# A change to a kernel

A Trainium2 kernel in raw Bass. Each change is traced through the code before it is run; then its result is given, and at the end why.

## The inputs

From the reference program:

~~~python
D_MODEL = 1024
BATCH = 1
SEQ = 512
DEPTH = 2
HEAD_DIM = 64
MLA_HEADS = 8
MLA_NOPE = 64
MLA_ROPE = 32
MLA_V = 64
MLA_Q_LORA = 384
MLA_KV_LORA = 256
ROPE_THETA = 10000.0
SWA_HEADS = 8
SWA_KV_HEADS = 2
SWA_WINDOW = 128
REL_BUCKETS = 32
REL_MAX_DIST = 128
FOX_HEADS = 16
D_FF = 4 * D_MODEL
D_PLE = 256
BLOCK_Q = 128
DN_ALPHA = (2 * DEPTH) ** 0.25
DN_BETA = (8 * DEPTH) ** -0.25
NORM_EPS = 1e-5
NEG_INF = -1e30
N_EVEN = (DEPTH + 1) // 2
N_ODD = DEPTH // 2
EVEN_SPLIT = (MLA_Q_LORA, MLA_KV_LORA, MLA_ROPE, SWA_HEADS * HEAD_DIM,
              SWA_KV_HEADS * HEAD_DIM, SWA_KV_HEADS * HEAD_DIM)
EVEN_IN = MLA_Q_LORA + MLA_KV_LORA + MLA_ROPE + (SWA_HEADS + 2 * SWA_KV_HEADS) * HEAD_DIM
EVEN_MIX = MLA_HEADS * MLA_V + SWA_HEADS * HEAD_DIM
ODD_SPLIT = (FOX_HEADS * HEAD_DIM, FOX_HEADS * HEAD_DIM, FOX_HEADS * HEAD_DIM, FOX_HEADS)
ODD_IN = 3 * FOX_HEADS * HEAD_DIM + FOX_HEADS
ODD_MIX = FOX_HEADS * HEAD_DIM
DEPTH_2 = 1
GLA_HEADS = 4
GLA_DK = 64
def setup_inputs(seed=0):
    out = dict(first_inputs(seed))
    for name, value in second_inputs(seed + 1).items():
        if name != "x":
            out[name + "_2"] = value
    return out
def setup_inputs(seed=0):
    import zlib
    import numpy as np
    out = dict(_drawn_inputs(seed))
    spreads = {}
    factors = {'ev_q_norm': 8.0,
     'ev_kv_norm': 8.0,
     'ev_sinks': 32.602,
     'ple_b_gate': 7.487,
     'b_gate_2': 8.0,
     'gla_norm_g_2': 7.882,
     'norm2_g_2': 4.797,
     'norm_f_g_2': 22.575,
     'rel_bias': 3.003}
    for name, (base, spread) in spreads.items():
        noise = np.random.default_rng([zlib.crc32(name.encode()), seed]).standard_normal(out[name].shape)
        drawn = base * np.exp(spread * noise) if base else spread * noise
        out[name] = __import__('jax').numpy.asarray(drawn.astype(out[name].dtype))
    for name, factor in factors.items():
        out[name] = (out[name] * factor).astype(out[name].dtype)
    return out
~~~

## The kernel

This version passes the check below. Parts that the changes do not touch are left out, as marked.

~~~python
from contextlib import ExitStack
import numpy as np
import concourse.bass as bass
from concourse import mybir
F32 = mybir.dt.float32
F32R = mybir.dt.float32r
ALU = mybir.AluOpType
ACT = mybir.ActivationFunctionType
P = 128
S = 512
T = S // P
D = 1024
KD = D // P
UNIT = 512
CHUNK = 2 * UNIT
RAW = 4
WS = 2
# ... lines 18 to 21 left out
HD = 64
MLA_H, SWA_H, FOX_H = 8, 8, 16
ROPE = 32
MLA_SCALE = (HD + ROPE) ** -0.5
Q_LORA, KV_LORA = 384, 256
# ... lines 27 to 38 left out
FIRST, CHUNKS = {}, 0
for _name, _n in STAGES:
    FIRST[_name] = CHUNKS
# ... lines 42 to 52 left out
E_FIRST = 6
E_FOX = 12
FOX0 = 16
# ... lines 56 to 78 left out
class Order:
    def __init__(self, engine, sem):
        self.engine, self.sem, self.n, self.extra = engine, sem, 0, 0
# ... lines 82 to 85 left out
    def mark(self, instruction):
        self.n += 1
        instruction.then_inc(self.sem, 1)
# ... lines 89 to 104 left out
def program(nc, d, out):
    ctx = ExitStack()
    with ctx:
        def sb(name, shape, dt=F32, at=ctx):
            return at.enter_context(nc.sbuf_tensor(name, shape, dt))
        def sem(name):
            return ctx.enter_context(nc.semaphore(name))
        X = sb("X", [P, T, D])
        XTH = sb("XTH", [P, KD, S], F32R)
        XTL = sb("XTL", [P, KD, S], F32R)
        RW = sb("RW", [P, RAW, CHUNK])
        WH = sb("WH", [P, WS, CHUNK], F32R)
        WL = sb("WL", [P, WS, CHUNK], F32R)
# ... lines 118 to 125 left out
        GAINS = sb("GAINS", [P, 7, KD])
# ... lines 127 to 130 left out
        RSTD = sb("RSTD", [P, T])
        MN = sb("MN", [P, 4, T])
        SM = sb("SM", [P, 4, T])
        ES = sb("ES", [P, 4, T])
        NB = sb("NB", [P, 4, T])
        PS = ctx.enter_context(nc.psum_tensor("PS", [P, 8, S], F32))
        PSF = PS[:, :, :].rearrange("p b n -> p (b n)")
        TRI = MASKROW[:, S - P:S]
        prepare = ExitStack()
        XS = sb("XS", [P, KD, S], at=prepare)
        CQ = sb("CQ", [P, T, Q_LORA + KV_LORA], at=prepare)
        CTH = sb("CTH", [P, 5, S], F32R, at=prepare)
        CTL = sb("CTL", [P, 5, S], F32R, at=prepare)
        ROT = sb("ROT", [P, 4, S], at=prepare)
        ONEHOT = sb("ONEHOT", [BUCKETS + 1, 3 * P], at=prepare)
        REL = sb("REL", [BUCKETS + 1, SWA_H], at=prepare)
        ROPET = sb("ROPET", [P, S], at=prepare)
        prepare.close()
        gates = ExitStack()
        STEPS = sb("STEPS", [P, 7 * P], at=gates)
        SWR = sb("SWR", [P, KD, RANK], at=gates)
        SWH = sb("SWH", [P, KD, P], F32R, at=gates)
# ... lines 153 to 158 left out
        gates.close()
        attend = ExitStack()
# ... lines 161 to 168 left out
        first = ExitStack()
        PB1 = sb("PB1", [P, 3, 1280], at=first)
        QM = sb("QM", [P, MLA_H, S], at=first)
        KMH = sb("KMH", [P, MLA_H, S], F32R, at=first)
        VM = sb("VM", [P, T, 512], at=first)
# ... lines 174 to 270 left out
        chunk_used = sem("chunk_used")
# ... lines 272 to 286 left out
        evac = sem("evacuated")
# ... lines 288 to 290 left out
        lat_turned = sem("latent_turned")
        lat_hi = sem("latent_hi")
        lat_lo = sem("latent_lo")
        k_rotated = sem("k_rotated")
        k_turned_hi = sem("k_rotated_hi")
# ... lines 296 to 301 stand in the diff
        vstaged = sem("values_staged")
        scored = sem("scored")
        masked = sem("masked")
        sunk = sem("sinks_exp")
        biased = sem("exp_biases")
        expd = sem("exponentials")
        summed = sem("exp_sums")
        normed = sem("normalised")
        last_normed = sem("last_normalised")
# ... lines 311 to 364 left out
        ve_own = sem("ve_own")
# ... lines 366 to 399 left out
        def _(pool):
            own = Order(pool, pool_own)
            def cut(i, j):
                pool.wait_ge(landed[j % RAW], 16 * (j // RAW + 1) + 16 * i)
                if j >= WS:
                    pool.wait_ge(chunk_used, j - WS + 1 + RAW * i)
                pool.sem_inc(hi_split, 1)
                pool.tensor_scalar(WH[:, j % WS, :], RW[:, j % RAW, :], 1.0, 1.0,
                                   ALU.mult, ALU.mult).then_inc(hi_split, 1)
                pool.wait_ge(hi_split, 2 * (j + 1) + 2 * RAW * i)
                pool.tensor_tensor(WL[:, j % WS, :], RW[:, j % RAW, :], WH[:, j % WS, :].bitcast(F32),
                                   ALU.subtract).then_inc(lo_split, 1)
            def stage(hi, lo, src, done):
                own(pool.tensor_scalar(hi, src, 1.0, 1.0, ALU.mult, ALU.mult))
                pool.tensor_tensor(lo, src, hi.bitcast(F32), ALU.subtract).then_inc(done, 1)
            def stage_mla(h):
                s = h % 2
                stage(AQH[0:96, s, :], AQL[0:96, s, :], QM[0:96, h, :], staged)
# ... lines 418 to 424 left out
            def normalise(h):
                kind, s = kind_of(h), h % prob_slots(h)
                pool.wait_ge(summed, h + 1)
                at = (WINDOW_AT + [896]) if kind == "swa" else (CAUSAL_AT + [1280])
                for i in range(T - 1 if kind == "mla" else T):
                    p = probs(h)[:, at[i]:at[i + 1]]
                    x = pool.tensor_scalar(p, p, SM[:, s, i:i + 1], 1.0, ALU.mult, ALU.mult)
                x.then_inc(normed, 1)
            own(pool.memset(ONE[:, :], 1.0))
            for j in range(RAW):
                cut(0, j)
            over_chunks(pool, RAW, FIRST["out0"], cut)
# ... lines 437 to 448 stand in the diff
                    pool.wait_ge(scored, 4 * (h - 1))
                    if h == 4:
                        pool.wait_ge(evac, E_FIRST)
                    stage_mla(h)
                elif h % 2 == 0 and h < FOX0:
# ... lines 454 to 456 left out
                    else:
                        stage_queries(h // 2 % 2, QS[:, (h - MLA_H) // 2, :])
                normalise(s + 1)
                p = (s + 1) // 2
                if s % 2 and p < 6:
# ... lines 462 to 467 stand in the diff
            stage(AQH[:, 0, :], AQL[:, 0, :], QF[:, 0, :], staged)
            cut(0, c + 3)
            stage(AKH[:, 0, :], AKL[:, 0, :], KF[:, 0, :], staged)
            cut(0, c + 4)
            stage(AQH[:, 1, :], AQL[:, 1, :], QF[:, 1, :], staged)
            cut(0, c + 5)
            stage(AKH[:, 1, :], AKL[:, 1, :], KF[:, 1, :], staged)
            cut(0, c + 6)
            pool.wait_ge(evac, E_FOX - 1)
            stage_values(0, VF[:, :, 0:P])
            cut(0, c + 7)
            cut(0, c + 8)
            normalise(FOX0)
            for s in range(15):
                if s % 2 == 0 and s + 4 < FOX_H:
                    n = (s + 4) // 2
                    pool.wait_ge(scored, 4 * (FOX0 + s + 2))
                    stage_pair(n % 2, QF[:, n, :], KF[:, n, :])
                if s % 2:
                    n = (s + 1) // 2
                    if n >= 2:
                        pool.wait_ge(o_ready, FOX0 + 2 * n - 2)
# ... lines 490 to 493 left out
        def _(pe):
            def mm(o, a, b, start, stop):
                return pe.matmul(o, a, b, start=start, stop=stop)
            def occupy(bank, n):
                for _ in range(n):
                    mm(PS[:, bank, :].rearrange("p (t n) -> p t n", t=T), IDLE[:, :],
                       IDLE[:, :].unsqueeze(1).to_broadcast([P, T, P]), True, True)
            def mm3(o, ah, al, bh, bl, start, stop):
                mm(o, ah, bh, start, False)
                mm(o, ah, bl, False, False)
                return mm(o, al, bh, False, stop)
# ... lines 505 to 507 left out
            def features(c, bank, r=0, new=0, freed=None, steps=None):
                columns, k_tiles = (0, P, 2 * P, 3 * P), KD
                for k in range(k_tiles):
                    cc, u = c + k // 2, UNIT * (k % 2)
# ... lines 512 to 521 left out
                    if k % 2:
                        x.then_inc(chunk_used, 1)
# ... lines 524 to 526 left out
            def tokens(c, bank, h=XTH, l=XTL, k_tiles=KD, new=0, steps=None, freed=None):
                for k in range(k_tiles):
                    cc, u = c + k // 2, UNIT * (k % 2)
                    if new:
                        pe.wait_ge(xt_ready, KD * (new - 1) + k + 1)
                    if k % 2 == 0:
                        chunk(cc)
                    for t in range(T):
                        if freed is not None and k == 0:
                            pe.wait_ge(emb_z, freed + t + 1)
                        ts = slice(t * P, (t + 1) * P)
                        w = slice(u, u + UNIT)
                        x = mm3(PS[:, bank + t, :], h[:, k, ts], l[:, k, ts],
                                WH[:, cc % WS, w], WL[:, cc % WS, w], k == 0, k == k_tiles - 1)
                    if k % 2:
                        x.then_inc(chunk_used, 1)
                        if steps:
                            for step, t in steps[k // 2]:
                                step(t)
            def wide(c, r, h, l, first, order=(0, 1, 2, 3), late=None):
# ... lines 547 to 551 left out
                x.then_inc(chunk_used, 1)
            def wide_tile(t, c, h, l, first, last):
                ts = slice(t * P, (t + 1) * P)
# ... lines 555 to 559 left out
            def wide_end(c, a, b, parts_ready=None):
# ... lines 561 to 565 left out
                for t in range(T):
# ... lines 567 to 581 left out
                    x.then_inc(*((tile_done, 1) if t < T - 1 else (chunk_used, 2)))
# ... lines 583 to 587 left out
            def qk(h):
                kind, s = kind_of(h), item_slot(h)
                if h:
                    pe.wait_ge(staged, staged_count(h))
                else:
                    pe.wait_ge(first_staged, 1)
                    pe.wait_ge(keys_lo, 4)
                if h:
                    pe.wait_ge(masked, 4 * h)
                a = 0 if kind == "mla" else HD * (h % 2)
                rows = slice(a, a + (96 if kind == "mla" else HD))
                for step, (i, _) in enumerate(block_order(kind)):
                    k0 = max(0, i - 1) * P if kind == "swa" else 0
                    n = (i + 1) * P - k0
                    bank, col = (WINDOW_S if kind == "swa" else CAUSAL_S)[i]
                    q = slice(i * P, (i + 1) * P)
                    o = PS[:, bank, col:col + n]
                    if kind == "mla":
                        kh, kl = KMH[rows, h, 0:n], key_lo(h)[rows, 0, 0:n]
                    else:
                        kh, kl = AKH[rows, s, k0:k0 + n], AKL[rows, s, k0:k0 + n]
                    x = mm3(o, AQH[rows, s, q], AQL[rows, s, q], kh, kl, True, kind != "fox")
                    if kind != "fox":
                        x.then_inc(scored, 1)
                    elif step % 2:
                        for j, _ in CAUSAL_ORDER[step - 1:step + 1]:
                            bank, col = CAUSAL_S[j]
                            diagonal = slice(col + j * P, col + (j + 1) * P)
                            x = mm(PS[:, bank, diagonal], IDENT_R[:, :], TRI_R[:, :], False, True)
                            x.then_inc(scored, 1)
# ... lines 618 to 632 left out
            def pv(h):
# ... lines 634 to 639 left out
                if window:
                    for kb in (0, 2, 1, 3):
                        n = min(2, T - kb) * P
                        p = slice(WINDOW_T[kb], WINDOW_T[kb] + n)
                        x = mm3(PS[:, bank, kb * P:kb * P + n], AVH[:, v, kb, :], AVL[:, v, kb, :],
                                PTH[:, s, p], PTL[:, s, p], kb == 0, kb == 3)
                else:
                    for kb in range(T):
                        n = S - kb * P
                        p = slice(CAUSAL_T[kb], CAUSAL_T[kb] + n)
                        x = mm3(PS[:, bank, kb * P:S], AVH[:, v, kb, :], AVL[:, v, kb, :],
                                PTH[:, s, p], PTL[:, s, p], kb == 0, kb == 3)
                x.then_inc(o_ready, 1)
            def attend(first):
# ... lines 654 to 671 stand in the diff
                        pv(h - 1)
                pv(last)
            def boundary(b, embed=None):
                add, kind, n = BOUND[b]
                if kind and not add:
                    pe.wait_ge(emb_z, 16)
                    occupy(4, 18)
                for t in range(T):
                    if kind and add and t >= 2:
                        if kind == "rms":
                            pe.wait_ge(var_ready, 4 * n + t + 1)
                            occupy(2 * t, 8 if t == 2 else 2)
                        elif not embed or t == 2:
                            pe.wait_ge(yt_copied, 5 * b + 1)
                            occupy(0, 7 if t == 2 else 2)
                    elif not kind and t == T - 1:
                        occupy(2 * t, 5)
                    if kind and t < T - 1:
                        pe.wait_ge(centred, 3 * n + t + 1)
                    elif kind:
# ... lines 692 to 742 left out
            def embed_tile(c, layer, half, t):
# ... lines 744 to 749 left out
                ts = slice(t * P, (t + 1) * P)
# ... lines 751 to 755 left out
                if t == T - 1:
                    pe.wait_ge(emb_tile, 8 * layer + 4 * half + 4)
                    pe.sem_inc(chunk_used, 1)
# ... lines 759 to 763 left out
            def biases(n):
                pe.wait_ge(evac, 1)
# ... lines 766 to 777 left out
            for k in range(KD):
                cc, u = c + k // 2, UNIT * (k % 2)
# ... lines 780 to 782 left out
                for t in range(T):
                    ts = slice(t * P, (t + 1) * P)
# ... lines 785 to 789 left out
                if k % 2:
                    x.then_inc(chunk_used, 1)
            c = FIRST["ckv"]
            for k in range(KD):
                cc, u = c + k // 2, UNIT * (k % 2)
                if k % 2 == 0:
                    chunk(cc)
                for t in range(T):
                    if k == 0 and t == 3:
                        pe.wait_ge(evac, 1)
                    ts = slice(t * P, (t + 1) * P)
# ... lines 801 to 805 left out
                if k % 2:
                    x.then_inc(chunk_used, 1)
# ... lines 808 to 811 left out
            for k in range(KD):
                cc, u = c + k // 2, UNIT * (k % 2)
                if k % 2 == 0:
                    chunk(cc)
                for m in range(4):
                    if k == 0 and m == 3:
                        pe.wait_ge(evac, 2)
                    w = slice(u + P * m, u + P * (m + 1))
                    x = mm3(PS[:, (6 + m) % 8, :], WH[:, cc % WS, w], WL[:, cc % WS, w],
                            XTH[:, k, :], XTL[:, k, :], k == 0, k == KD - 1)
                if k % 2:
                    x.then_inc(chunk_used, 1)
            pe.wait_ge(evac, 2)
            pe.wait_ge(lat_normed, 1)
            for n, f in enumerate(LATENTS):
                if n == 4:
                    pe.wait_ge(evac, 3)
# ... lines 829 to 831 left out
            pe.wait_ge(lat_lo, 2)
            chunk(FIRST["kn"])
            for k in range(2):
                for m in range(4):
                    w = slice(UNIT * k + P * m, UNIT * k + P * (m + 1))
# ... lines 837 to 866 stand in the diff
                boundary(b)
                hidden(FIRST[name_up], groups, g0, b + 2)
                down(FIRST[name_down], k_tiles, groups, g0, k0)
            block_end(0, "out0", "up0", "down0", 8, 0, 32, 0)
            boundary(1, lambda t: embed_tile(FIRST["ple0"], 0, 0, t))
# ... lines 872 to 875 left out
            def forget_logits(_):
                pe.wait_ge(evac, 7)
                pe.wait_ge(gates_z, 1)
                for k in range(KD):
                    x = mm3(PS[:, 0, :], SWH[:, k, :], SWL[:, k, :], XTH[:, k, :], XTL[:, k, :],
# ... lines 881 to 888 left out
            def forget_sums(_):
                pe.wait_ge(evac, 8)
# ... lines 891 to 905 left out
            pe.wait_ge(evac, 9)
            tokens(chunk0 + 16, 0)
            pe.wait_ge(evac, 10)
            def first_scores(h):
                pe.wait_ge(evac, E_FOX - 1)
# ... lines 911 to 919 left out
            def low_rank(_):
                pe.wait_ge(evac, 13)
# ... lines 922 to 935 left out
            pe.wait_ge(evac, 14)
# ... lines 937 to 1008 left out
        def _(ve):
            own = Order(ve, ve_own)
            M, A, SUB, MAX, MIN = ALU.mult, ALU.add, ALU.subtract, ALU.max, ALU.min
            def spread(ap, n, at=1):
                shape = list(ap.shape)
                return ap.unsqueeze(at).to_broadcast(shape[:at] + [n] + shape[at:])
# ... lines 1015 to 1017 left out
            for j in range(4):
                w = slice(2 * j, 2 * j + 2)
                ve.wait_ge(xt_hi, j + 1)
                ve.tensor_tensor(XTL[:, w, :], XS[:, w, :], XTH[:, w, :].bitcast(F32), SUB).then_inc(xt_ready, 2)
# ... lines 1022 to 1025 left out
            ve.tensor_scalar(NSINK[:, :], SINK[:, :], -1.0, None, M).then_inc(consts_made, 1)
            ve.wait_ge(chunk_used, FIRST["ckv"])
            ve.tensor_copy(KS[:, :], PS[:, 0, :])
            ve.tensor_copy(CQ[:, :, 0:Q_LORA], PS[:, 4:8, 0:Q_LORA]).then_inc(evac, 1)
            ve.wait_ge(evac, 1)
            for t in range(T):
                ve.bn_stats(CBN[:, t, :], CQ[:, t, 0:Q_LORA])
            for n in range(4):
                ve.wait_ge(bias_made, n + 1)
                ve.tensor_scalar(QM[:, 2 * n:2 * n + 2, 0:3 * P], PS[:, 6:8, 0:3 * P], -1.0, None,
                                 M).then_inc(bias_out, 1)
            ve.wait_ge(chunk_used, FIRST["qs"])
            rope_k, rope_s = ROPET[HD:96, :], ROPET[96:P, :]
# ... lines 1039 to 1041 left out
            ve.tensor_copy(CQ[:, :, Q_LORA:], PS[:, 1:5, 0:KV_LORA]).then_inc(evac, 1)
            ve.wait_ge(evac, 2)
            ve.tensor_tensor(ROT[HD:96, 2, :], ROT[HD:96, 0, :], ROT[HD:96, 1, :], A).then_inc(k_rotated, 1)
# ... lines 1045 to 1050 left out
            own(ve.tensor_tensor(CMV[:, :, 0], CMV[:, :, 0], CMV[:, :, 0], M))
            ve.tensor_tensor(CMV[:, :, 1], CMV[:, :, 0], CMV[:, :, 1], A).then_inc(lat_sq, 1)
            ve.wait_ge(lat_std, 1)
            own(ve.reciprocal(CRS[:, :], CSTD[:, :]))
            for j in range(8):
                w = slice(0, Q_LORA) if j < T else slice(Q_LORA, Q_LORA + KV_LORA)
                x = ve.tensor_scalar(CQ[:, j % T, w], CQ[:, j % T, w], CRS[:, j:j + 1], None, M)
            x.then_inc(lat_normed, 1)
            ve.wait_ge(chunk_used, FIRST["kn"])
            ve.tensor_scalar(QS[:, 2:4, :], PS[:, 0:2, :], -HD ** -0.5, None, M)
            ve.tensor_scalar(QS[:, 0:2, :], PS[:, 6:8, :], -HD ** -0.5, None, M).then_inc(evac, 1)
            for n, f in enumerate(LATENTS):
                ve.wait_ge(lat_hi, n + 1)
                ve.scalar_tensor_tensor(CTL[:, f, :], PS[:, 2 + n, :], GAIN[:, f:f + 1],
                                        CTH[:, f, :].bitcast(F32), M, SUB).then_inc(lat_lo, 1)
            ve.wait_ge(k_turned_hi, 1)
            ve.tensor_tensor(key_lo(0)[HD:96, 0, :], ROT[HD:96, 2, :], KMH[HD:96, 0, :].bitcast(F32),
                             SUB).then_inc(k_turned_lo, 1)
            for e in range(2):
                ve.wait_ge(plain_out, 2 + e)
                for m in range(0, T, 2):
                    h = 2 * m + e
                    ve.tensor_tensor(key_lo(h, 3)[0:HD, 0::2, :], PS[HD * e:HD * (e + 1), m:m + 2, :],
# ... lines 1074 to 1100 stand in the diff
                if kind == "swa":
                    ve.wait_ge(sunk, h - 7)
                    own(ve.tensor_tensor(SM[:, s, :], SM[:, s, :], ES[:, s, :], A))
                ve.reciprocal(SM[:, s, :], SM[:, s, :]).then_inc(summed, 1)
            def mask(h):
                kind, s = kind_of(h), h % prob_slots(h)
                if h >= FOX0 + 4:
                    ve.wait_ge(turned, h - 3)
                elif h >= 3:
                    ve.wait_ge(turned, min(h - 2, FOX0))
                if kind == "fox":
                    ve.wait_ge(bc_landed[h % 2], 16 * ((h - FOX0) // 2 + 1))
                for i, in_bank in block_order(kind):
                    n = min(i + 1, 2) * P if kind == "swa" else (i + 1) * P
                    at = (WINDOW_AT if kind == "swa" else CAUSAL_AT)[i]
                    bank, col = (WINDOW_S if kind == "swa" else CAUSAL_S)[i]
                    init = 3e38
                    if kind == "mla":
                        other = MASKROW[:, S - n:S]
                    elif kind == "swa":
                        g = swa_head(h)
                        other, init = BIAS[:, g, 2 * P - n:2 * P], NSINK[:, g:g + 1]
                    else:
                        other = BC[:, h % 2, 0:n]
                    ve.wait_ge(scored, 4 * h + in_bank)
                    x = ve.tensor_tensor_reduce(out=probs(h)[:, at:at + n], in0=PS[:, bank, col:col + n],
                                                in1=other, scale=1.0, scalar=init, op0=A, op1=MIN,
                                                accum_out=MN[:, s, i:i + 1])
                    x.then_inc(masked, 1)
            def exp_bias(h):
                if h >= FOX0:
                    s = h % prob_slots(h)
                    ve.wait_ge(masked, 4 * (h + 1))
                    cq = CTOK[:, :, h - FOX0:h - FOX0 + 1]
                    nb, mn = (v[:, s, :].unsqueeze(2) for v in (NB, MN))
                    own(ve.tensor_tensor(nb, mn, cq, SUB))
                    ve.tensor_tensor(nb, nb, cq, A).then_inc(biased, 1)
# ... lines 1138 to 1141 left out
                                 PTH[:, h % 2, 0:n].bitcast(F32), SUB).then_inc(pt_lo, 1)
            def out_lo(h):
                rows, tile = slice(HD * (h % 2), HD * (h % 2 + 1)), out_tile(h)
                ve.wait_ge(o_hi, h + 1)
                ve.tensor_tensor(XTL[rows, tile, :], PS[rows, 6 + h % 2, :],
# ... lines 1147 to 1159 stand in the diff
                        exp_bias(h + 2)
                    if h < last:
                        sums(h + 1)
# ... lines 1163 to 1168 stand in the diff
            added = [0]
            def affine(n, t):
                if t < T - 1:
                    ve.wait_ge(centred, 3 * n + t + 1)
                else:
                    ve.wait_ge(last_centred, n + 1)
                own(ve.tensor_tensor(X[:, t, :], X[:, t, :], G[:, 0, :], M))
                ve.tensor_tensor(X[:, t, :], X[:, t, :], G[:, 1, :], A).then_inc(y_ready, 1)
            def boundary(b, end, embedding_layer=None):
                add, kind, n = BOUND[b]
                layer = kind == "layer"
                def residual(t):
                    if add:
                        if t < T - 1:
                            ve.wait_ge(tile_done, 3 * added[0] + t + 1)
                        else:
                            ve.wait_ge(chunk_used, end)
                        a = ALPHA if layer else 1.0
                        if layer:
                            sums = PSF[:, D * t:D * (t + 1)]
                            own(ve.scalar_tensor_tensor(sums, X[:, t, :], a, sums, M, A,
                                                        accum_out=MV[:, t, 0:1]))
                            ve.tensor_scalar(MV[:, t, 0:1], MV[:, t, 0:1], -1.0 / D, None,
                                             M).then_inc(var_ready, 1)
                        else:
                            ve.scalar_tensor_tensor(X[:, t, :], X[:, t, :], a, PSF[:, D * t:D * (t + 1)],
                                                    M, A).then_inc(var_ready, 1)
                def scale(t):
# ... lines 1197 to 1199 left out
                def normed_tile(t):
                    x, scale_t, done = X[:, t, :], RSTD[:, t:t + 1], last_centred if t == T - 1 else centred
                    if layer:
                        ve.tensor_scalar(x, PSF[:, D * t:D * (t + 1)], MV[:, t, 0:1], scale_t,
                                         A, M).then_inc(done, 1)
                    elif b < 7:
                        ve.wait_ge(var_ready, 4 * n + t + 1)
                        ve.tensor_scalar(YN[:, t, :], x, scale_t, None, M).then_inc(done, 1)
                    else:
                        ve.wait_ge(vec_landed, 144)
                        ve.wait_ge(var_ready, 4 * n + t + 1)
                        ve.scalar_tensor_tensor(x, x, scale_t, G[:, 0, :], M, M).then_inc(y_ready, 1)
# ... lines 1212 to 1243 left out
            def squares(c, r0, g, r):
                ve.wait_ge(chunk_used, c + 4 * (g + 1) + 8 * r)
# ... lines 1246 to 1260 left out
            def gated_hidden(c, r0):
                def one(g, bank, r):
                    ve.wait_ge(gated, g + 1 + 2 * r)
                    h = HT[:, bass.ds(2 * g + 4 * r, 2), :]
                    ve.tensor_tensor(h, PS[:, bank + 2:bank + 4, :], GT[:, :, :], M).then_inc(relued, 1)
# ... lines 1266 to 1279 left out
            def split_hidden(c, k_tiles):
                with ve.Fori(0, k_tiles // 2 - 1) as r:
                    own.extra = 2 * r
                    for k in (2, 3):
                        ve.wait_ge(chunk_used, c + k - 1 + 2 * r)
# ... lines 1285 to 1293 left out
            def embedding(c, layer, b):
                for half in range(2):
                    w = slice(UNIT * half, UNIT * (half + 1))
                    n = 8 * layer + 4 * half
                    ve.wait_ge(chunk_used, c + 4 * half + 5)
                    for t in range(T):
                        ve.tensor_tensor(SG[:, t, :], PS[:, 4 + t, :], BG[:, w], A).then_inc(emb_z, 1)
# ... lines 1301 to 1304 left out
                    for t in range(T):
                        ve.wait_ge(emb_tile, n + t + 1)
                        ve.wait_ge(emb_sig, n + t + 1)
                        ve.tensor_tensor(SG[:, t, :], SG[:, t, :], PS[:, t, :], M).then_inc(emb_x, 1)
# ... lines 1309 to 1324 left out
            def pad_parts(hi, lo, src, done):
# ... lines 1326 to 1328 left out
                ve.tensor_tensor(lo[:, :, 0:RANK], src[:, :, :], hi[:, :, 0:RANK].bitcast(F32), SUB).then_inc(done, 1)
# ... lines 1330 to 1332 left out
            ve.wait_ge(chunk_used, c + 4)
            ve.tensor_scalar(QF[:, 0:4, :], PS[:, 0:4, :], -HD ** -0.5, None, M).then_inc(evac, 1)
# ... lines 1335 to 1340 left out
            ve.scalar_tensor_tensor(LA[:, :], LZ[:, :], -1.0, LZ[:, :], M, MAX).then_inc(gates_z, 1)
            ve.wait_ge(gates_ln, 1)
            ve.scalar_tensor_tensor(LF[:, :], LZ[:, :], 0.0, LA[:, :], MIN, SUB).then_inc(gates_log, 1)
            ve.wait_ge(chunk_used, c + 8)
            ve.tensor_scalar(QF[:, 4:8, :], PS[:, 4:8, :], -HD ** -0.5, None, M).then_inc(evac, 1)
# ... lines 1346 to 1348 left out
            ve.wait_ge(chunk_used, c + 12)
            ve.tensor_copy(KF[:, 0:4, :], PS[:, 0:4, :]).then_inc(evac, 1)
            ve.wait_ge(chunk_used, c + 16)
            ve.tensor_copy(KF[:, 4:8, :], PS[:, 4:8, :]).then_inc(evac, 1)
            ve.wait_ge(chunk_used, c + 20)
            ve.tensor_copy(VF[:, :, 0:UNIT], PS[:, 0:4, :]).then_inc(evac, 1)
# ... lines 1355 to 1370 left out
            ve.wait_ge(chunk_used, c + 4)
            ve.tensor_scalar(QG[:, :, :], PS[:, 0:2, :], DK ** -0.5, None, M)
            ve.tensor_copy(KG[:, :, :], PS[:, 2:4, :]).then_inc(evac, 1)
# ... lines 1374 to 1381 left out
            ve.wait_ge(chunk_used, c + 8)
            own(ve.tensor_copy(VH[:, :, :], PS[:, 4:8, :]))
            ve.tensor_tensor(VL[:, :, :], PS[:, 4:8, :], VH[:, :, :].bitcast(F32), SUB).then_inc(evac, 1)
# ... lines 1385 to 1440 left out
            def norm_output(t):
# ... lines 1442 to 1449 left out
                ve.tensor_tensor(OMV[:, :, 1], OMV[:, :, 0], OMV[:, :, 1], A).then_inc(out_sq, 1)
# ... lines 1451 to 1456 left out
                ve.tensor_tensor(OT[:, t, :], OT[:, t, :], GG[:, t, :], M).then_inc(out_gated, 1)
# ... lines 1458 to 1486 left out
            for f in range(T):
                ve.wait_ge(mix_out, 12 + f + 1)
                ve.tensor_tensor(CV[:, f, :], CV[:, f, :], QK[:, f, :], M).then_inc(conv_done, 1)
# ... lines 1490 to 1497 left out
        def _(act):
            own = Order(act, act_own)
            F = ACT
            def load(o, i, done):
                act.dma_start(o, i).then_inc(done, 16)
# ... lines 1503 to 1505 left out
            for j in range(4):
                w = slice(2 * j, 2 * j + 2)
                act.wait_ge(xs_landed[j], 16)
                act.copy(XTH[:, w, :], XS[:, w, :]).then_inc(xt_hi, 1)
# ... lines 1510 to 1521 left out
            act.dma_start(d["bias_rows"], QM[:, :, 0:3 * P]).then_inc(bias_stored, 16)
# ... lines 1523 to 1525 left out
            act.copy(KMH[HD:96, 0, :], ROT[HD:96, 2, :]).then_inc(k_turned_hi, 1)
            act.wait_ge(lat_sq, 1)
            act.activation(CSTD[:, :], CMV[:, :, 1], F.Sqrt, bias=EPS[:, 0:1]).then_inc(lat_std, 1)
            def spread_key(o, i, n):
                return act.copy(o, i.bitcast(F32).unsqueeze(1).to_broadcast([96 - HD, n, S]))
            act.wait_ge(k_turned_hi, 1)
            spread_key(KMH[HD:96, 1:, :], KMH[HD:96, 0, :], MLA_H - 1)
            for n, f in enumerate(LATENTS):
                act.wait_ge(lat_turned, n + 1)
                act.activation(CTH[:, f, :], PS[:, 2 + n, :], F.Copy, scale=GAIN[:, f:f + 1]).then_inc(lat_hi, 1)
            act.wait_ge(k_turned_lo, 1)
            spread_key(XTH[HD:96, T + 1:, :], key_lo(0)[HD:96, 0, :], T - 1)
            spread_key(XTL[HD:96, T:, :], key_lo(0)[HD:96, 0, :], T).then_inc(plain_out, 1)
# ... lines 1539 to 1554 stand in the diff
                bias = NB if kind == "fox" else MN
                if kind == "fox":
                    act.wait_ge(biased, h + 1 - FOX0)
                for done, (i, _) in enumerate(block_order(kind)):
                    if kind != "fox":
                        act.wait_ge(masked, 4 * h + done + 1)
                    p = probs(h)[:, at[i]:at[i + 1]]
                    act.activation(p, p, F.Exp, bias=bias[:, s, i:i + 1], scale=-1.0,
                                   accum_out=SM[:, s, i:i + 1]).then_inc(expd, 1)
                if kind == "swa":
                    g = swa_head(h)
                    act.activation(ES[:, s, :], MN[:, s, :], F.Exp, bias=SINK[:, g:g + 1]).then_inc(sunk, 1)
            def normalise_last(h):
                if h < MLA_H:
                    act.wait_ge(summed, h + 1)
                    p = probs(h)[:, CAUSAL_AT[T - 1]:1280]
                    act.activation(p, p, F.Copy,
                                   scale=SM[:, h % prob_slots(h), T - 1:T]).then_inc(last_normed, 1)
            def probs_hi(h):
# ... lines 1574 to 1577 left out
                act.copy(PTH[:, h % 2, 0:n], PSF[:, 3 * S:3 * S + n]).then_inc(pt_hi, 1)
            def out_hi(h):
                rows, tile = slice(HD * (h % 2), HD * (h % 2 + 1)), out_tile(h)
                act.wait_ge(o_ready, h + 1)
                act.copy(XTH[rows, tile, :], PS[rows, 6 + h % 2, :]).then_inc(o_hi, 1)
# ... lines 1583 to 1593 stand in the diff
                    probs_hi(h)
                    if h + 2 <= last:
                        exps(h + 2)
                    if h < last:
                        normalise_last(h + 1)
# ... lines 1599 to 1606 left out
            def boundary(b):
                add, kind, n = BOUND[b]
                layer = kind == "layer"
                def deviation(t):
                    act.wait_ge(var_ready, 4 * n + t + 1)
                    if layer:
                        own(act.activation(YN[:, t, :], PSF[:, D * t:D * (t + 1)], F.Square,
# ... lines 1614 to 1618 left out
                def copy_out(t, ks=slice(0, KD)):
                    act.wait_ge(x_turned, 4 * b + t + 1)
                    src = PSF[:, D * t:D * (t + 1)].rearrange("p (k n) -> p k n", k=KD)
                    act.copy(YT[:, ks, t * P:(t + 1) * P], src[:, ks, :]).then_inc(yt_copied, 1)
# ... lines 1623 to 1627 left out
                if b < 7:
                    copy_out(T - 2)
                    copy_out(T - 1, slice(0, KD // 2))
                    if kind:
                        act.wait_ge(yt_copied, 5 * b + 4)
                        for k in range(1, KD):
# ... lines 1634 to 1637 left out
                            if layer:
                                x = act.activation(y, y, F.Identity, bias=BIASES[:, n, k:k + 1],
                                                   scale=GAINS[:, n, k:k + 1])
# ... lines 1641 to 1645 left out
            def embedding_inputs(layer, tiles_split):
# ... lines 1647 to 1650 left out
                act.copy(EH[:, :, :], ER[:, :, :]).then_inc(emb_hi, 1)
            def embedding(layer):
                for half in range(2):
                    for t in range(T):
                        act.wait_ge(emb_z, 8 * layer + 4 * half + t + 1)
                        act.activation(SG[:, t, :], SG[:, t, :], F.Sigmoid).then_inc(emb_sig, 1)
# ... lines 1657 to 1671 left out
            act.activation(LA[:, :], LA[:, :], F.Ln, bias=1.0).then_inc(gates_ln, 1)
# ... lines 1673 to 1691 left out
            act.activation(GA[:, :, :], GA[:, :, :], F.Ln, bias=1.0).then_inc(gla_act, 1)
            act.wait_ge(chunk_used, FIRST["gla"] + 12)
            for t in range(T):
                act.activation(GG[:, t, :], PS[:, t, :], F.Silu).then_inc(mix_out, 1)
            act.wait_ge(gla_prep, 5)
            ends = BT[:, :, :].rearrange("p f (n c) -> p f n c", c=GCH)[:, :, :, GCH - 1]
            act.activation(QI[:, :, :], BT[:, :, :], F.Exp).then_inc(gla_act, 1)
            act.activation(DEC[:, :, :], ends, F.Exp)
            act.activation(KI[:, :, :], BT[:, :, :], F.Exp, scale=-1.0).then_inc(gla_act, 1)
            act.activation(KK[:, :, :], KK[:, :, :], F.Exp).then_inc(gla_act, 1)
            def copy_banks(o, chunks):
                act.wait_ge(chunk_used, chunks)
                for m in range(4):
                    act.copy(o[:, m, :], PS[:, m, :]).then_inc(mix_out, 1)
            def output_out(t):
                act.wait_ge(gla_out, t + 1)
                act.copy(OT[:, t, :], PS[:, 6, :]).then_inc(out_copied, 1)
            def output_std(t):
                act.wait_ge(out_sq, t + 1)
                act.activation(OSTD[:, :], OMV[:, :, 1], F.Sqrt, bias=EPS[:, 1:2]).then_inc(out_std, 1)
# ... lines 1712 to 1724 left out
            for f in range(T):
                act.wait_ge(conv_done, f + 1)
                act.copy(XTH[:, 4 + f, :], CV[:, f, :]).then_inc(conv_hi, 1)
            boundary(6)
            vectors(7)
            def gate(g, bank, r):
                if g:
                    act.wait_ge(relued, 16 + g + 2 * r)
                act.wait_ge(chunk_used, FIRST["ffn"] + 4 * (g + 1) + 8 * r)
                act.activation(GT[:, :, :], PS[:, bank:bank + 2, :], F.Silu).then_inc(gated, 1)
# ... lines 1735 to 1739 left out
def units(w):
    r, n = w.shape
    return w.reshape(r // P, P, n // UNIT, UNIT).transpose(0, 2, 1, 3)
def by_group(w):
    return units(w).transpose(1, 0, 2, 3).reshape(-1, P, UNIT)
def by_row(w):
    return units(w).reshape(-1, P, UNIT)
def stream_of(i):
    w = i["ev_w_in"][0]
    c_q, c_kv, k_r, q_s, k_s, v_s = np.split(w, np.cumsum([Q_LORA, KV_LORA, ROPE, 512, P]), axis=1)
    swap = lambda v: np.concatenate([v[..., ROPE // 2:], v[..., :ROPE // 2]], -1)
    pairs = lambda v, ax: np.take(v, [j for p in range(4) for j in (p, p + 4)], axis=ax)
    q_s = pairs(q_s.reshape(D, SWA_H, HD), 1).reshape(D, 512)
    pad = np.zeros((D, 64), w.dtype)
    parts = [by_group(np.concatenate([c_q, k_s], 1)),
             by_group(np.concatenate([c_kv, v_s, k_r, swap(k_r), pad], 1)), by_group(q_s)]
# ... lines 1756 to 1763 stand in the diff
        up, down = i["w_up"][layer], i["w_down"][layer]
        g, e = i["ple_w_gate"][layer], i["ple_w_proj"][layer]
        out = [by_group(up), by_row(down)]
        for half in range(2):
            w = slice(UNIT * half, UNIT * (half + 1))
            out += [by_group(g[:, w]), by_group(e[:, w])] if half else [by_group(e[:, w]), by_group(g[:, w])]
        return out
    parts += [by_row(wo)] + dense(0)
    parts += [by_group(i["od_w_in"][0][:, :3 * D]), by_row(i["od_w_out"][0])] + dense(1)
    w = i["w_in_2"][0]
    parts += [by_group(np.concatenate([w[:, :1536], w[:, 2064:], w[:, 1552:2064]], 1)), by_row(i["w_out_2"][0])]
    gate, up = (i[n][0].reshape(D, D_FF2 // 256, 256) for n in ("w_ffn_gate_2", "w_ffn_up_2"))
    parts += [by_group(np.concatenate([gate, up], 2).reshape(D, 2 * D_FF2)), by_row(i["w_ffn_down_2"][0])]
    s = np.concatenate(parts, 0)
    return np.ascontiguousarray(s.reshape(CHUNKS, 2, P, UNIT).transpose(0, 2, 1, 3).reshape(CHUNKS, P, CHUNK))
def shape_constants():
# ... lines 1780 to 1787 left out
    rope = np.zeros((P, S), f)
    rope[64:96] = np.tile(np.cos(ang), (2, 1))
# ... lines 1790 to 1841 left out
~~~

## The check

Each version is built for the chip and then run in the instruction-level simulator with its race detector on. The run must end, and the outputs must be finite and agree with the reference within bounds. A version can fail by a data race, a semaphore race, a deadlock, NaN or inf, wrong values, a read of memory that it has not written, or a refusal by the build. The simulator fills memory that was never written with NaN and refuses most reads of bytes that still belong to an earlier tile.

## Change 1, to the kernel above

~~~diff
--- before.py
+++ after.py
@@ -296,6 +296,9 @@
         k_turned_lo = sem("k_rotated_lo")
         keys_lo = sem("keys_lo")
         queries_out = sem("queries_out")
+        values_out = sem("values_out")
+        queries_summed = sem("queries_summed")
+        late_rotated = sem("late_rotated")
         plain_out = sem("plain_out")
         first_staged = sem("first_staged")
         staged = sem("staged")
@@ -437,12 +440,12 @@
             pool.wait_ge(plain_out, 4)
             pool.wait_ge(first_staged, 1)
             stage_mla(1)
-            cut(0, FIRST["out0"])
-            pool.wait_ge(plain_out, 6)
+            pool.wait_ge(plain_out, 5)
             stage_values(0, VM[:, :, 0:P])
+            normalise(0)
             pool.wait_ge(scored, 4)
+            pool.wait_ge(queries_summed, 1)
             stage_mla(2)
-            normalise(0)
             for s in range(15):
                 h = s + 3
                 if h < MLA_H:
@@ -462,6 +465,8 @@
                     if p >= 2:
                         pool.wait_ge(o_ready, 2 * p - 2)
                     stage_values(p % 2, VM[:, :, p * P:(p + 1) * P] if p < 4 else VS[:, :, :])
+                if s == 12:
+                    cut(0, FIRST["out0"])
             c = FIRST["fox"] + 16
             over_chunks(pool, FIRST["out0"] + WS - 1, c + 3, cut)
             pool.wait_ge(evac, E_FOX - 3)
@@ -654,18 +659,18 @@
                 last = first + 15
                 if first == 0:
                     occupy(3, 8)
-                    qk(first)
-                    occupy(3, 6)
-                    qk(first + 1)
-                    occupy(3, 5)
                 for h in range(first, last + 1):
-                    if h == 1:
-                        occupy(7, 7)
                     if h + 2 <= last:
                         qk(h + 2)
                     if h == FOX0:
                         pe.wait_ge(evac, E_FOX)
+                    elif h == 0:
+                        pe.wait_ge(plain_out, 6)
+                        pe.wait_ge(late_rotated, 1)
                     if h == first + 1:
+                        if first == 0:
+                            pe.wait_ge(plain_out, 7)
+                            pe.wait_ge(evac, 5)
                         occupy(7, 5)
                     turn(h)
                     if h > first:
@@ -837,30 +842,41 @@
                     x = mm3(PS[:, m, :], WH[:, FIRST["kn"] % WS, w], WL[:, FIRST["kn"] % WS, w],
                             CTH[:, 3 + k, :], CTL[:, 3 + k, :], k == 0, k == 1)
             x.then_inc(chunk_used, 1)
-            for n in range(6):
-                half, k = n // 3, n % 3
+            def late_piece(n):
                 cc, u = FIRST["uq"] + n // 2, UNIT * (n % 2)
-                if k == 0:
-                    if half:
-                        pe.wait_ge(plain_out, 3)
-                        pe.wait_ge(keys_lo, 4)
-                    else:
-                        pe.wait_ge(lat_lo, 5)
                 if n % 2 == 0:
                     chunk(cc)
                 for m in range(4):
                     w = slice(u + P * m, u + P * (m + 1))
-                    x = mm3(PS[:, 4 * (1 - half) + m, :], WH[:, cc % WS, w], WL[:, cc % WS, w],
-                            CTH[:, k, :], CTL[:, k, :], k == 0, k == 2)
+                    if n in (3, 4):
+                        k, ts = n - 3, slice(P * m, P * (m + 1))
+                        x = mm3(PS[:, m, :], CTH[:, 3 + k, ts], CTL[:, 3 + k, ts],
+                                WH[:, cc % WS, u:u + UNIT], WL[:, cc % WS, u:u + UNIT], k == 0, k == 1)
+                    else:
+                        k = n if n < 3 else n - 5
+                        x = mm3(PS[:, 4 + m, :], WH[:, cc % WS, w], WL[:, cc % WS, w],
+                                CTH[:, k, :], CTL[:, k, :], k == 0, k == 2)
                 if n % 2:
                     x.then_inc(chunk_used, 1)
                 elif n == 2:
                     x.then_inc(queries_out, 1)
+                elif n == 4:
+                    x.then_inc(values_out, 1)
+            pe.wait_ge(lat_lo, 5)
+            for n in range(3):
+                late_piece(n)
+            pe.wait_ge(plain_out, 3)
+            pe.wait_ge(keys_lo, 4)
+            late_piece(3)
+            late_piece(4)
             pe.wait_ge(plain_out, 4)
             pe.wait_ge(evac, 4)
-            tokens(FIRST["vm"], 4, CTH[:, 3:5, :], CTL[:, 3:5, :], 2)
+            late_piece(5)
+            late_piece(6)
             pe.wait_ge(plain_out, 5)
-            pe.wait_ge(evac, 5)
+            qk(0)
+            late_piece(7)
+            qk(1)
             attend(0)
             def block_end(b, name_out, name_up, name_down, groups, g0, k_tiles, k0):
                 outward(FIRST[name_out], 16 if b == 0 else 32)
@@ -1074,27 +1090,26 @@
                                      KMH[0:HD, h:h + 3:2, :].bitcast(F32), SUB).then_inc(keys_lo, 1)
             ve.wait_ge(bias_landed, 16)
             ve.wait_ge(plain_out, 1)
-            def rope(half):
-                b, hs = slice(4 * (1 - half), 4 * (1 - half) + 4), slice(4 * half, 4 * half + 4)
-                own.mark(ve.scalar_tensor_tensor(ROT[HD:96, :, :], PS[96:P, b, :], -MLA_SCALE,
-                                                 spread(rope_s, 4), M, M))
-                ve.scalar_tensor_tensor(QM[HD:96, hs, :], PS[HD:96, b, :], -MLA_SCALE, spread(rope_k, 4),
-                                        M, M).then_inc(evac, 1)
+            def rope(h, n, done):
+                b, hs, slots = slice(4 + h % 4, 4 + h % 4 + n), slice(h, h + n), slice(h % 4, h % 4 + n)
+                own.mark(ve.scalar_tensor_tensor(ROT[HD:96, slots, :], PS[96:P, b, :], -MLA_SCALE,
+                                                 spread(rope_s, n), M, M))
+                ve.scalar_tensor_tensor(QM[HD:96, hs, :], PS[HD:96, b, :], -MLA_SCALE, spread(rope_k, n),
+                                        M, M).then_inc(done, 1)
                 own.settled()
-                ve.wait_ge(evac, 4 + half)
             def rope_sum(h, n):
                 q = QM[HD:96, h:h + n, :]
                 return ve.tensor_tensor(q, q, ROT[HD:96, h % 4:h % 4 + n, :], A)
             ve.wait_ge(queries_out, 1)
-            rope(0)
-            own(rope_sum(0, 4))
+            rope(0, 4, evac)
+            ve.wait_ge(evac, 4)
+            own(rope_sum(0, 2))
             ve.wait_ge(plain_out, 4)
             own(ve.tensor_copy(AQH[0:96, 0, :], QM[0:96, 0, :]))
             ve.tensor_tensor(AQL[0:96, 0, :], QM[0:96, 0, :], AQH[0:96, 0, :].bitcast(F32),
                              SUB).then_inc(first_staged, 1)
-            ve.wait_ge(chunk_used, FIRST["uq"] + 3)
-            rope(1)
-            own(rope_sum(4, 2))
+            rope_sum(2, 2).then_inc(queries_summed, 1)
+            ve.wait_ge(queries_summed, 1)
             def sums(h):
                 kind, s = kind_of(h), h % prob_slots(h)
                 ve.wait_ge(expd, 4 * (h + 1))
@@ -1147,13 +1162,18 @@
                                  XTH[rows, tile, :].bitcast(F32), SUB).then_inc(o_lo, 1)
             def attend(first):
                 last = first + 15
-                for h in (first, first + 1):
-                    mask(h)
-                    exp_bias(h)
-                    if h == 0:
-                        rope_sum(6, 2).then_inc(evac, 1)
-                        ve.wait_ge(evac, E_FIRST)
-                sums(first)
+                mask(first)
+                exp_bias(first)
+                if first == 0:
+                    sums(first)
+                    ve.wait_ge(chunk_used, FIRST["out0"])
+                    rope(4, 2, late_rotated)
+                mask(first + 1)
+                exp_bias(first + 1)
+                if first == 0:
+                    rope(6, 2, evac)
+                else:
+                    sums(first)
                 for h in range(first, last + 1):
                     if h + 2 <= last:
                         mask(h + 2)
@@ -1163,6 +1183,11 @@
                     if h >= first + 2:
                         out_lo(h - 2)
                     probs_lo(h)
+                    if h == 0:
+                        ve.wait_ge(late_rotated, 1)
+                        ve.wait_ge(evac, 5)
+                        rope_sum(4, 4).then_inc(evac, 1)
+                        ve.wait_ge(evac, E_FIRST)
                 out_lo(last - 1)
                 out_lo(last)
             attend(0)
@@ -1539,16 +1564,13 @@
             act.wait_ge(chunk_used, FIRST["uq"])
             for e in range(2):
                 act.copy(KMH[0:HD, e::2, :], PS[HD * e:HD * (e + 1), 0:4, :]).then_inc(plain_out, 1)
-            for half in range(2):
-                b = slice(4 * (1 - half), 4 * (1 - half) + 4)
-                if half:
-                    act.wait_ge(chunk_used, FIRST["uq"] + 3)
-                else:
-                    act.wait_ge(queries_out, 1)
-                act.activation(QM[0:HD, 4 * half:4 * half + 4, :], PS[0:HD, b, :], F.Copy,
-                               scale=-MLA_SCALE).then_inc(plain_out, 1)
-            act.wait_ge(chunk_used, FIRST["out0"])
-            act.copy(VM[:, :, :], PS[:, 4:8, :]).then_inc(plain_out, 1)
+            def queries(h, n):
+                b = slice(4 + h % 4, 4 + h % 4 + n)
+                act.activation(QM[0:HD, h:h + n, :], PS[0:HD, b, :], F.Copy, scale=-MLA_SCALE).then_inc(plain_out, 1)
+            act.wait_ge(queries_out, 1)
+            queries(0, 4)
+            act.wait_ge(values_out, 1)
+            act.copy(VM[:, :, :], PS[:, 0:4, :]).then_inc(plain_out, 1)
             def exps(h):
                 kind, s = kind_of(h), h % prob_slots(h)
                 at = (WINDOW_AT + [896]) if kind == "swa" else (CAUSAL_AT + [1280])
@@ -1583,11 +1605,16 @@
             def attend(first):
                 last = first + 15
                 exps(first)
+                if first == 0:
+                    normalise_last(first)
+                    act.wait_ge(chunk_used, FIRST["out0"])
+                    queries(4, 2)
                 exps(first + 1)
-                if first == FOX0:
+                if first == 0:
+                    queries(6, 2)
+                else:
                     act.wait_ge(chunk_used, FIRST["fox"] + 24)
                     act.copy(VF[:, :, UNIT:], PS[:, 4:8, :]).then_inc(evac, 1)
-                normalise_last(first)
                 for h in range(first, last + 1):
                     if h >= first + 2:
                         out_hi(h - 2)
@@ -1756,8 +1783,8 @@
     uq = i["ev_w_uq"][0].reshape(Q_LORA, MLA_H, HD + ROPE)
     uq = np.concatenate([uq, swap(uq[..., HD:])], -1).reshape(Q_LORA, MLA_H * P)
     ukv = i["ev_w_ukv"][0].reshape(KV_LORA, MLA_H, 2, HD)
-    parts += [by_group(ukv[:, :, 0].reshape(KV_LORA, 512)), by_group(uq),
-              by_group(ukv[:, :, 1].reshape(KV_LORA, 512))]
+    uq, values = by_group(uq), by_group(ukv[:, :, 1].reshape(KV_LORA, 512))
+    parts += [by_group(ukv[:, :, 0].reshape(KV_LORA, 512)), uq[:3], values, uq[3:]]
     wo = i["ev_w_out"][0]
     wo = np.concatenate([wo[:512], pairs(wo[512:].reshape(SWA_H, HD, D), 0).reshape(512, D)], 0)
     def dense(layer):
~~~

### Trace

1. The diff, hunk by hunk.
 - Semaphores: `values_out`, `queries_summed` and `late_rotated` are added.
 - Pool: `cut(0, FIRST["out0"])` moves to `s == 12`. The `plain_out` wait drops from 6 to 5. `normalise(0)` moves before the `scored` wait, and `stage_mla(2)` also waits for `queries_summed`.
 - PE attend: `qk(0)`/`qk(1)` leave the function. Waits on `plain_out` 6, `late_rotated` 1, `plain_out` 7 and `evac` 5 are added.
 - PE weights: `late_piece(0..7)` replaces six uq pieces plus `tokens`. Queries use banks 4-7 and values use banks 0-3.
 - VE: `rope(h, n, done)` writes ROT slots `h % 4`. `rope(4, 2)` now runs after `mask(0)` and `sums(0)`, `rope(6, 2)` after `mask(1)`, and `rope_sum(4, 4)` after `probs_lo(0)`.
 - ACT: `queries(4, 2)` and `queries(6, 2)` move among the exponentials. VM is copied from banks 0-3.
 - Host: the stream becomes kn, `uq[:3]`, values, `uq[3:]`.

2. Does the stream match the pieces? uq has 3 row tiles x 2 groups = 6 units and values has 2, so 8 units make 4 chunks, uq..uq+3. Pieces 0-2 are group 0, 3-4 are values with k = 0, 1, and 5-7 give `k = n - 5` = 0, 1, 2. `chunk(cc)` is called at n = 0, 2, 4, 6 and `chunk_used` rises at 1, 3, 5, 7, which reaches `FIRST["out0"]` after piece 7. Values take a [128, 128] stationary tile and 512 columns, so they fit one bank. The numbering holds.

3. Can the cuts block? Cutting uq+3 needs `chunk_used` at uq+2, met by piece 3. Piece 3 waits only for `plain_out` 3 and `keys_lo` 4. At s = 12 the cut of out0 needs `chunk_used` out0-1, met long before, and `over_chunks` resumes at out0+1. Each chunk is cut once, in order, so the `hi_split` counts stay right.

4. PSUM reuse, by counts. `plain_out` is 1 for spread keys, 2-3 for KMH, 4 for queries 0-3, 5 for VM, 6 for heads 4-5 and 7 for heads 6-7. `evac` is 4 for the first rope, 5 for `rope(6, 2)` and 6 for `rope_sum(4, 4)`. Pieces 5-7 overwrite banks 4-7 after `plain_out` 4 and `evac` 4, so both readers are finished. `qk(0)` follows `plain_out` 5, when banks 0-3 are copied.
 The turned probabilities occupy `PSF[:, 3 * S:3 * S + n]`, with n up to 1280: banks 3-5. `plain_out` 6 and `late_rotated` 1 release 4-5 before `turn(0)`. `pv(0)` and `occupy(7, 5)` come after `plain_out` 7 and `evac` 5, releasing 6-7. ACT reads rows 0-63 and VE rows 64-127 of those banks; different quadrants do not collide according to the Trainium skill's PSUM page.

5. Does `stage_mla(4)` see rows 0-63 of QM? Pool waits only for `plain_out` 5, but also for `evac` 6. That increment follows `probs_lo(0)`, which consumes ACT's `probs_hi(0)`; ACT is a strict FIFO and has issued both late `queries` by then. The wait inside `probs_lo` is left out, but its paired `pt_hi` increment is printed. No fault is established here. `stage_mla(2)` and `(3)` have `queries_summed` 1 and `plain_out` 4.

6. Is there a cycle? PE runs `qk(0)`, then piece 7, with no wait for late VE work. VE goes through `mask(0)`, `sums(0)` (needs `expd` 4), then `chunk_used` out0. ACT has `exps(0)`, `normalise_last(0)` (needs `summed` 1), then `queries(4, 2)`. `qk(1)` needs `masked` 4 and pool's `stage_mla(1)`. Every wait has an earlier supplier, so the first heads proceed.

7. Which bytes does ROT share? `prepare` is closed before `gates` and `attend` are allocated, so its tensors are reused. Offsets from that base, per partition: XS 16384 bytes; CQ 16384-26624; CTH 26624-36864; CTL 36864-47104; ROT 47104-55296 (2048 per slot); ONEHOT and REL follow; ROPET ends near 58912.
 The declarations at lines 161-168 are left out. The uses imply eight tensors: AQH, AQL, AKH, AKL as [P, 2, 512], AVH, AVL as [P, 2, 4, 128], and PTH, PTL as [P, 2, 1280]. They total 6 x 4096 + 2 x 10240 = 45056.
 `PB1 = sb("PB1", [P, 3, 1280], at=first)` then begins at 45056, with slot 0 at 45056-50176, slot 1 at 50176-55296 and slot 2 at 55296-60416. QM would start at 60416, beyond `prepare`, as its early bias use requires.

8. Does the removed order fit that placement? Formerly both `rope(0)` and `rope(1)` wrote ROT before `mask(0)`. `own(rope_sum(4, 2))` finished reading ROT 0-1 before `mask(0)` wrote PB1 slot 0. `rope_sum(6, 2)` read ROT 2-3 after `mask(0)` and was waited through `evac` before `mask(1)` wrote slot 1. ROT 0-1 cover 47104-51200 and ROT 2-3 cover 51200-55296, so that order is exactly safe for the inferred overlap.

9. Run the new order. `mask(0)` fills PB1 slot 0, ACT exponentiates it in place, and `sums(0)` raises `summed` to 1. Pool `normalise(0)` and ACT `normalise_last(0)` then read and write that slot, and PE will transpose it. VE goes on: `ve.wait_ge(chunk_used, FIRST["out0"])`, then `rope(4, 2, late_rotated)` writes `ROT[HD:96, 0:2, :]`, bytes 47104-51200 on partitions 64-95. Slot 0 columns 512-1279 are bytes 47104-50176.
 What orders that write after normalisation or the transpose? Nothing: `chunk_used` comes from piece 7, which depends on neither `normed` nor `last_normed`. `turn(0)` even waits for `late_rotated`, so the probabilities are overwritten before it reads them.

10. The second half repeats this. `mask(1)` writes slot 1, 50176-55296, and ACT `exps(1)` rewrites it after `masked`. VE's `rope(6, 2, evac)` writes ROT 2-3 there without waiting for `expd`. Later `rope_sum(4, 4)` reads ROT after those slots have been used for probabilities. ROPET lies in slot 2, but both ropes precede `mask(2)`, so its contents survive until then.

11. Other overlap: piece 7 reads CTH[2]/CTL[2], outside PB1; CTL[4] begins at 45056 but values finish before `qk(0)`. PTH is written only after piece 7. These accesses close.

12. The leading fault is the unordered ROT write against `normalise(0)`/`normalise_last(0)` on PB1 slot 0, followed by the same pattern on slot 1. Wrong values would also follow, but the race detector should meet the accesses first. The hidden attend declarations leave some doubt; the forecast is a data race.

Verdict before the run: it fails with a data race (chance of passing: 23 in 100).

### Result

The version failed with a data race.

~~~text
RaceCondition: Single-core race (core 0)
WRITE(ROT) without proper synchronization with prior op WRITE(PB1) which is Activation instruction #40, but this WRITE is only synchronized with Activation instructions through #39.
Prior Instruction I-10456 : ACT Activation wait:S[exp_sums]>=1 out=[dt.float32@PB1_set+768:[[3840, 128], [1, 512]]] in=[dt.float32@PB1_set+768:[[3840, 128], [1, 512]], 0, dt.float32@SM_set+3:[[16, 128], [1, 1]], 0] func=ActivationFunctionType.Copy  update:S[last_normalised]++1
Current Instruction I-8527 : DVE TensorScalarPtr wait:S[chunk_used]>=17 out=[dt.float32@ROT_set+131072:[[2048, 32], [1, 1024]]] in=[dt.float32@PS_set+395264:[[4096, 32], [1, 1024]], -0.10206207261596575, dt.float32@ROPET_set+49152:[[512, 32], [0, 2], [1, 512]]] op0=AluOpType.mult reverse0=False op1=AluOpType.mult reverse1=False apply_transpose=False is_tensor_scalar_addr=False is_scalar_tensor_tensor=True is_tensor_tensor_scan=False negate_second_output=False  update:S[ve_own]++1
~~~

## Trying a fix

Step 9 found it: the WRITE(ROT) is `rope(4, 2, late_rotated)`, waiting only for `chunk_used` 17, while Activation #40 is `normalise_last(0)` writing PB1. Step 10 has the slot 1 twin. The late rotary product needs storage outside PB1; its own PSUM banks can hold it.

~~~diff
--- before.py
+++ after.py
@@ -453,4 +453,5 @@
                     if h == 4:
                         pool.wait_ge(evac, E_FIRST)
+                        pool.wait_ge(plain_out, 7)
                     stage_mla(h)
                 elif h % 2 == 0 and h < FOX0:
@@ -671,5 +672,5 @@
                         if first == 0:
                             pe.wait_ge(plain_out, 7)
-                            pe.wait_ge(evac, 5)
+                            pe.wait_ge(evac, E_FIRST)
                         occupy(7, 5)
                     turn(h)
@@ -1098,4 +1099,10 @@
                                         M, M).then_inc(done, 1)
                 own.settled()
+            def rope_late(h, n, done, count):
+                b = slice(4 + h % 4, 4 + h % 4 + n)
+                q, part = QM[HD:96, h:h + n, :], PS[HD:96, b, :]
+                own(ve.scalar_tensor_tensor(q, part, -MLA_SCALE, spread(rope_k, n), M, M))
+                own(ve.scalar_tensor_tensor(part, PS[96:P, b, :], -MLA_SCALE, spread(rope_s, n), M, M))
+                ve.tensor_tensor(q, q, part, A).then_inc(done, count)
             def rope_sum(h, n):
                 q = QM[HD:96, h:h + n, :]
@@ -1168,9 +1175,10 @@
                     sums(first)
                     ve.wait_ge(chunk_used, FIRST["out0"])
-                    rope(4, 2, late_rotated)
+                    rope_late(4, 2, late_rotated, 1)
                 mask(first + 1)
                 exp_bias(first + 1)
                 if first == 0:
-                    rope(6, 2, evac)
+                    rope_late(6, 2, evac, 2)
+                    ve.wait_ge(evac, E_FIRST)
                 else:
                     sums(first)
@@ -1184,9 +1192,4 @@
                         out_lo(h - 2)
                     probs_lo(h)
-                    if h == 0:
-                        ve.wait_ge(late_rotated, 1)
-                        ve.wait_ge(evac, 5)
-                        rope_sum(4, 4).then_inc(evac, 1)
-                        ve.wait_ge(evac, E_FIRST)
                 out_lo(last - 1)
                 out_lo(last)
~~~

No late rotary instruction touches ROT now, so both PB1 slots are free of it. The sums finish before banks 4-5 and 6-7 are released, `evac` still reaches `E_FIRST`, and `plain_out` 7 covers ACT's rows before `stage_mla(4)`. New risks are VE writes to PSUM beside ACT reads in other quadrants and the `evac` step of 2. A second fault in the left-out attend lines could still show. Chance of passing: 77 in 100.

The patched version passed the check.

The pass confirms that the late rotation no longer touches live `PB1` bytes; the patched version was not run on a chip. It cures the fault by adding into `QM` straight from PSUM. It gives up the sum deferred behind `probs_lo(0)`: VE now sums before `mask(1)` and `mask(2)` and settles each product. Pool's `plain_out` 7 wait was not tested alone; for head 4, `normalise(1)` already follows `queries(4, 2)`.

## Why change 1 failed

A write to aliased bytes needs an order after the last access to them by every engine; the rule comes from the message and the code. Before the change, the finished sums protected these lines: every use of `ROT` under a slot of `PB1` ended before that slot was first filled.

A chip would be harmed: its engines order themselves only through semaphores, and `turn(0)` waits for the rotation, so it reads slot 0 after the live probabilities are overwritten.

The trace in hindsight. Step 9 decided it, with the right pair of accesses. With `PB1` inferred at 45056, columns 768-1279 are bytes 48128-50176, inside `ROT` 0-1 at 47104-51200. Step 7's placement rested on left-out declarations; the message bears out the overlap, not each offset.

One closure in step 10 is unsupported: "both ropes precede `mask(2)`, so its contents survive". That is issue order. The second operation of `rope(6, 2)` reads `ROPET` and signals `evac` 5, which the failing version awaits only after `mask(2)`. The patched version waits for `E_FIRST` before it. Whether that alone would be reported was not run. The slot 1 overlap in step 10 is likely real and was not reported by a run; the patched version removes it too, since the late heads no longer use `ROT`.

To carry over. When work is moved later past the first use of a later phase's buffers, work out the byte ranges of every scratch tensor it still writes or reads from a closed allocation scope, and require an order between those accesses and the accesses of each new owner to the same bytes. Either the scratch use has finished before the owner's first write, as the kernel before the change arranged, or the owner's last use has finished before the scratch is written again. A scratch value that is still to be read must be read before the owner's first write or be kept elsewhere.
